# A change to a kernel

A Trainium2 kernel in Tile. Each change is traced through the code before it is run; then its result is given, and at the end why.

## The inputs

From the reference program:

~~~python
D_MODEL = 1024
BATCH = 1
SEQ = 1024
DEPTH = 1
DEC_BATCH = 1
DEC_SEQ = 64
PAST_LEN = 1024
CHUNK = 64
N_PREV_CHUNKS = 8
BAND_PAST = N_PREV_CHUNKS * CHUNK
BAND = BAND_PAST + CHUNK
HEAD_DIM = 64
H_A = 8
H_B = 8
WIDTH_A = H_A * HEAD_DIM
WIDTH_B = H_B * HEAD_DIM
MIX_WIDTH = WIDTH_A + WIDTH_B
IN_COLS = 3 * WIDTH_A + 3 * WIDTH_B + H_B
REL_CLIP = 128
Q_BLOCK = 128
N_MEM = 256
H_M = 4
HEAD_DIM_M = D_MODEL // H_M
D_FF = 2816
CONV_W = 3
EPS = 1e-6
kernel_name = "hybrid_chunk_band_fox_stream_step"
_drawn_inputs = setup_inputs
def setup_inputs(seed: int = 0) -> dict:
    key = jax.random.key(seed)
    ks = jax.random.split(key, 32)
    f32 = jnp.float32
    L = DEPTH
    la = min(BAND_PAST, PAST_LEN)
    def nrm(k, shape, scale=1.0):
        return jax.random.normal(k, shape, f32) * scale
    def gain(k, shape):
        return 1.0 + 0.1 * nrm(k, shape)
    return {
        'x_prompt': nrm(ks[0], (BATCH, SEQ, D_MODEL)),
        'x_sample': nrm(ks[1], (DEC_BATCH, DEC_SEQ, D_MODEL)),
        'cache_a_k': nrm(ks[2], (L, DEC_BATCH, la, H_A, HEAD_DIM)),
        'cache_a_v': nrm(ks[3], (L, DEC_BATCH, la, H_A, HEAD_DIM)),
        'cache_b_k': nrm(ks[4], (L, DEC_BATCH, PAST_LEN, H_B, HEAD_DIM)),
        'cache_b_v': nrm(ks[5], (L, DEC_BATCH, PAST_LEN, H_B, HEAD_DIM)),
        'cache_b_logf': jax.nn.log_sigmoid(3.0 + nrm(ks[6], (L, DEC_BATCH, PAST_LEN, H_B))),
        'cache_mem_k': nrm(ks[7], (L, DEC_BATCH, N_MEM, H_M, HEAD_DIM_M)),
        'cache_mem_v': nrm(ks[8], (L, DEC_BATCH, N_MEM, H_M, HEAD_DIM_M)),
        'state_conv': nrm(ks[9], (L, DEC_BATCH, CONV_W - 1, D_FF)),
        'mem_prompt': nrm(ks[10], (BATCH, N_MEM, D_MODEL)),
        'w_in': nrm(ks[11], (L, D_MODEL, IN_COLS), D_MODEL ** -0.5),
        'b_f': 3.0 + 0.1 * nrm(ks[12], (L, H_B)),
        'g_qa': gain(ks[13], (L, HEAD_DIM)),
        'g_ka': gain(ks[14], (L, HEAD_DIM)),
        'rel_bias': nrm(ks[15], (L, H_A, 2 * REL_CLIP + 1), 0.1),
        'g_qb': gain(ks[16], (L, HEAD_DIM)),
        'g_kb': gain(ks[17], (L, HEAD_DIM)),
        'w_o': nrm(ks[18], (L, MIX_WIDTH, D_MODEL), MIX_WIDTH ** -0.5),
        'g_norm1': gain(ks[19], (L, D_MODEL)),
        'g_norm2': gain(ks[20], (L, D_MODEL)),
        'g_mem': gain(ks[21], (L, D_MODEL)),
        'w_mq': nrm(ks[22], (L, D_MODEL, D_MODEL), D_MODEL ** -0.5),
        'w_mkv': nrm(ks[23], (L, D_MODEL, 2 * D_MODEL), D_MODEL ** -0.5),
        'g_mq': gain(ks[24], (L, HEAD_DIM_M)),
        'g_mk': gain(ks[25], (L, HEAD_DIM_M)),
        'w_mo': nrm(ks[26], (L, D_MODEL, D_MODEL), D_MODEL ** -0.5),
        'g_norm3': gain(ks[27], (L, D_MODEL)),
        'w_up': nrm(ks[28], (L, D_MODEL, 2 * D_FF), D_MODEL ** -0.5),
        'w_conv': nrm(ks[29], (L, CONV_W, D_FF), CONV_W ** -0.5),
        'b_conv': nrm(ks[30], (L, D_FF), 0.02),
        'w_down': nrm(ks[31], (L, D_FF, D_MODEL), D_FF ** -0.5),
    }
def setup_inputs(seed=0):
    import zlib
    import numpy as np
    out = dict(_drawn_inputs(seed))
    spreads = {}
    factors = {'cache_b_logf': 2.864,
     'g_qa': 7.228,
     'rel_bias': 8.0,
     'g_norm2': 4.99,
     'g_mq': 4.36,
     'b_conv': 5.477}
    for name, (base, spread) in spreads.items():
        noise = np.random.default_rng([zlib.crc32(name.encode()), seed]).standard_normal(out[name].shape)
        drawn = base * np.exp(spread * noise) if base else spread * noise
        out[name] = __import__('jax').numpy.asarray(drawn.astype(out[name].dtype))
    for name, factor in factors.items():
        out[name] = (out[name] * factor).astype(out[name].dtype)
    return out
~~~

## The kernel

This version passes the check below. Parts that the changes do not touch are left out, as marked.

~~~python
from contextlib import ExitStack
import concourse.bass as bass
import concourse.tile as tile
from concourse import mybir
from concourse._compat import with_exitstack
F32 = mybir.dt.float32
F32R = mybir.dt.float32r
ACT = mybir.ActivationFunctionType
ALU = mybir.AluOpType
AX = mybir.AxisListType
PSUM = bass.MemoryType.PSUM
DRAM = bass.MemoryType.DRAM
P = 128
T = 1024
S = 64
N = T + S
D = 1024
KT = 8
NT = T // P
# ... lines 20 to 27 left out
EPS = 1e-6
# ... lines 29 to 32 left out
H, Q = N // 2, N // 4
ROWS = (0, 4, 1, 5, 2, 6, 3, 7)
NG = NF // 2
@with_exitstack
def hybrid_step(ctx: ExitStack, tc: tile.TileContext, i: dict, o: dict):
    nc = tc.nc
    act, dve, pool, pe = nc.scalar, nc.vector, nc.gpsimd, nc.tensor
    def f32(ap):
        return ap.bitcast(F32)
    act.preload_act_table_set("natural_log_exp_and_others")
    const = ctx.enter_context(tc.tile_pool(name="const", bufs=1, side="left"))
    dram = ctx.enter_context(tc.tile_pool(name="dram", bufs=1, space=DRAM))
    ident = const.tile([P, P], F32, name="ident")
    pool.memset(ident, 0.0)
    pool.affine_select(out=ident, in_=ident, compare_op=ALU.not_equal, fill=1.0, base=0,
                       pattern=[[-1, P]], channel_multiplier=1)
    gcol = const.tile([P, 4, KT], F32, name="gcol")
    mhalf = const.tile([P, 4], F32, name="mhalf")
    dve.memset(mhalf, -0.5)
    gk = const.tile([P, 2, 64], F32, name="gk")
    gd = const.tile([P, 2, 2], F32, name="gd")
    bfb = const.tile([P, 8], F32, name="bfb")
# ... lines 55 to 61 stand in the diff
        y = pl.tile([rows, n], F32, name="rsq_y", bufs=3)
        a = pl.tile([rows, n], F32, name="rsq_a", bufs=3)
        act.activation(y, ms, ACT.Ln)
        act.activation(y, y, ACT.Exp, scale=-0.5)
        dve.tensor_tensor(a, ms, y, op=ALU.mult)
        dve.scalar_tensor_tensor(a, a, -0.5, y, op0=ALU.mult, op1=ALU.mult)
        dve.scalar_tensor_tensor(out, a, 1.5, y, op0=ALU.add, op1=ALU.mult)
# ... lines 69 to 81 stand in the diff
    wk = right.enter_context(tc.tile_pool(name="wk", bufs=1, side="right"))
    heads = ExitStack()
    wa = heads.enter_context(tc.tile_pool(name="wa", bufs=1, side="right"))
    def bank(tag):
        return ps.tile([P, 512], F32, name=tag, bufs=1 if tag in ("tq", "O") else 2)
    left = ExitStack()
    xp = left.enter_context(tc.tile_pool(name="xp", bufs=1, side="left"))
    wp = left.enter_context(tc.tile_pool(name="wp", bufs=1, side="left"))
    x2 = [xp.tile([P, KT, T], F32R, name=f"x{n}") for n in ("hi", "lo")]
    xs = xp.tile([P, KT, 2, S], F32R, name="xs")
    def load_w(p, k):
        nw = 392 if p == 0 else 384
        raw = wp.tile([P, 392], F32, name="wraw", bufs=4)
        nc.sync.dma_start(raw[:, :nw], i["w0"][k] if p == 0 else i["w1"][p - 1, k])
        return raw
    def split_w(p, k, raw):
        nw = 392 if p == 0 else 384
        hi = wp.tile([P, 392], F32R, name="whi", bufs=12)
        lo = wp.tile([P, 392], F32R, name="wlo", bufs=12)
        act.copy(hi[:, :nw], raw[:, :nw])
        e = dve if k % 2 and (p == 0 or k > 3) else pool
        e.tensor_tensor(lo[:, :nw], raw[:, :nw], f32(hi[:, :nw]), op=ALU.subtract)
        return hi, lo
    def split_x(hi, lo, raw, k, first):
        if k % 2 and first:
            pool.tensor_scalar(hi, raw, gcol[:, 0, k:k + 1], 1.0, op0=ALU.mult, op1=ALU.mult)
        else:
            act.activation(hi, raw, ACT.Copy, scale=gcol[:, 0, k:k + 1])
        dve.scalar_tensor_tensor(lo, raw, gcol[:, 0, k:k + 1], f32(hi), op0=ALU.mult, op1=ALU.subtract)
    def mem_stats():
        for t in range(2):
            xn = wk.tile([P, N], F32, name="s", bufs=4)
            nc.sync.dma_start(xn[:, :D], i["mem"][t * P:(t + 1) * P])
            act.activation(xn[:, :D], xn[:, :D], ACT.Square, scale=1.0 / 32, accum_out=msum[:, t:t + 1])
# ... lines 116 to 138 stand in the diff
            raw = f32(wk.tile([P, 4, 2, P], F32R, name=("pth", "ptl")[z], bufs=2)).rearrange("p k a t -> p k (a t)")
        else:
            raw = wk.tile([P, N], F32, name="s", bufs=4)[:, :4 * n].rearrange("p (k t) -> p k t", k=4)
        nc.sync.dma_start(raw, i["xT"][4 * z:4 * z + 4, :, c * 256:c * 256 + n].rearrange("k p t -> p k t"))
        return raw
    def split_col(c, k, raw):
        dst = [xs[:, k, a] for a in range(2)] if c == 4 else [a[:, k, c * 256:(c + 1) * 256] for a in x2]
# ... lines 146 to 155 stand in the diff
    wraws, xraws = [load_w(0, 0)], [wk.tile([P, N], F32, name="s", bufs=4)[:, :1024].rearrange("p (k t) -> p k t", k=4) for _ in range(2)]
    def load_x0(a, b):
        nc.sync.dma_start(xraws[a // 4][:, a % 4:a % 4 + b - a], i["xT"][a:b, :, 0:256].rearrange("k p t -> p k t"))
    load_x0(0, 2)
    nc.sync.dma_start(gcol, i["gcol"].rearrange("n p k -> p n k"))
    wraws.append(load_w(0, 1))
    load_x0(2, 4)
    wraws += [load_w(0, k) for k in (2, 3)]
    load_x0(4, 8)
    for k in (4, 6):
# ... lines 166 to 186 stand in the diff
        def __init__(self):
            self.kh = wa.tile([P, 2, 256], F32R, name="kh", bufs=5)
            self.kl = wa.tile([P, 2, 256], F32R, name="kl", bufs=5)
            self.v = wa.tile([P, 2, 2, 2, 64], F32R, name="v", bufs=5)
            self.q = wa.tile([P, 2, 256], F32R, name="q", bufs=2)
    groups = {}
    def squares(src, rows):
        sq = wk.tile([P, 256], F32, name="sq", bufs=2)
        act.activation(sq[:rows], src, ACT.Square, scale=0.125)
        return sq
    def qk_norm(p, sq, raw, eps_ap, rows):
        kind = p // 4
        m = wa.tile([P, 4], F32, name="m", bufs=3)
        r = wa.tile([P, 4], F32, name="r", bufs=3)
        dve.tensor_reduce(m[:rows], sq[:rows].rearrange("p (h d) -> p h d", h=4), axis=AX.X, op=ALU.add)
        qk = wa.tile([P, 4, 2, 64], F32, name="qk", bufs=2)
        if kind == 0:
            pool.tensor_scalar(m[:rows], m[:rows], eps_ap, 1.0, op0=ALU.add, op1=ALU.mult)
            pool.tensor_tensor(r[:rows], m[:rows], mhalf[:rows, 0:4], op=ALU.pow)
            pool.tensor_tensor(qk[:rows], raw[:rows, :256].rearrange("p (h o d) -> p h o d", h=4, o=1).broadcast_to([rows, 4, 2, 64]),
                               r[:rows].rearrange("p (h o d) -> p h o d", o=1, d=1).broadcast_to([rows, 4, 2, 64]), op=ALU.mult)
        else:
            dve.tensor_scalar(m[:rows], m[:rows], eps_ap, None, op0=ALU.add)
            pool.tensor_tensor(r[:rows], m[:rows], mhalf[:rows, 0:4], op=ALU.pow)
            for h in range(4):
                pool.tensor_scalar(qk[:rows, h],
                                   raw[:rows, h * 64:(h + 1) * 64].rearrange("p (o d) -> p o d", o=1).broadcast_to([rows, 2, 64]),
                                   r[:rows, h:h + 1], 1.0, op0=ALU.mult, op1=ALU.mult)
        ko = wa.tile([P, 2, 64], F32, name="ko", bufs=2)
        pool.tensor_tensor(ko[:rows], qk[:rows, 2:4].rearrange("p h a d -> p (h a d)")[:, 64:192].rearrange("p (h d) -> p h d", h=2),
                           gk[:rows, kind:kind + 1].broadcast_to([rows, 2, 64]), op=ALU.mult)
        return qk, ko.rearrange("p h d -> p (h d)")
    def gained(*items, at_once=False):
        for n, (hi, lo, src, g, rows) in enumerate(items):
            if n == 0 or not at_once:
                for h, _, s, e, _ in items if at_once else items[n:n + 1]:
                    act.activation(h, s, ACT.Copy, scale=e)
            dve.scalar_tensor_tensor(lo, src[rows], g[rows], f32(hi[rows]), op0=ALU.mult, op1=ALU.subtract)
# ... lines 225 to 242 left out
    def products(p, t):
        nw = 392 if p == 0 else 384
        pj = bank("pj")
# ... lines 246 to 249 left out
    def proj(p, t, pj):
# ... lines 251 to 253 left out
        raw = wa.tile([P, 256], F32, name="qkraw", bufs=2)
        act.copy(raw, pj[:, 0:256])
        sq = squares(pj[:, 0:256], P)
        vf = wa.tile([P, 2, 64], F32, name="vf", bufs=2)
        act.activation(vf.rearrange("p h d -> p (h d)"), pj[:, 256:384], ACT.Copy, scale=rstd1[:, t:t + 1])
        if p == 0:
            dve.scalar_tensor_tensor(flog[:, t], pj[:, 384:392], rstd1[:, t:t + 1], bfb, op0=ALU.mult, op1=ALU.add)
        qk = kflat = None
        def norm():
            nonlocal qk, kflat
            qk, kflat = qk_norm(p, sq, raw, eps1[:, t:t + 1], P)
            dve.tensor_copy(g.v[:, j, :, 0], vf)
            dve.tensor_tensor(g.v[:, j, :, 1], vf, f32(g.v[:, j, :, 0]), op=ALU.subtract)
        def turn():
            tq = bank("tq").rearrange("p (a b) -> p a b", a=4)
# ... lines 269 to 283 left out
    def proj_sample(p, subs):
        nw = 392 if p == 0 else 384
        pj = bank("pj")
# ... lines 287 to 292 left out
        sq = squares(sm[:, 0:256], S)
        vf = wa.tile([P, 2, 64], F32, name="vf", bufs=2)
        act.activation(vf[:S].rearrange("p h d -> p (h d)"), sm[:, 256:384], ACT.Copy, scale=rstd1[:S, 8:9])
        if p == 0:
            dve.scalar_tensor_tensor(flog[:S, 8], sm[:, 384:392], rstd1[:S, 8:9], bfb[:S], op0=ALU.mult, op1=ALU.add)
        qk = ko = None
        def norm():
            nonlocal qk, ko
            qk, ko = qk_norm(p, sq, sm, eps1[:S, 8:9], S)
# ... lines 302 to 310 left out
    def forget():
# ... lines 312 to 318 left out
        def logs():
            act.activation(z, fl, ACT.Abs)
            act.activation(z, z, ACT.Exp, scale=-1.0)
# ... lines 322 to 325 left out
            dve.tensor_tensor(c, c, u, op=ALU.mult)
            dve.tensor_tensor(z, z, c, op=ALU.subtract)
            dve.scalar_tensor_tensor(lf.rearrange("p t h -> p (t h)"), fl, 0.0, z, op0=ALU.min, op1=ALU.subtract)
            nc.sync.dma_start(o["logf"][0:T].rearrange("(t p) h -> p t h", p=P), lf[:, 0:NT])
            nc.sync.dma_start(o["logf"][T:N], lf[:S, NT])
        def turned(c0):
            nonlocal lt
            if c0 == 0:
                lt = wk.tile([P, N], F32, name="s", bufs=4)
            tp = bank("tq").rearrange("p (a b) -> p a b", a=4)
# ... lines 336 to 340 left out
            else:
                dve.tensor_copy(ls, tp[:8, 0, :S])
        def scan(n):
            nonlocal lt, cs
            cs = wk.tile([P, N], F32, name="s", bufs=4)
            if n == N:
                lt = wk.tile([P, N], F32, name="s", bufs=4)
                nc.sync.dma_start(lt[:8, 0:T], i["clogf"])
                dve.tensor_copy(lt[:8, T:N], ls)
            dve.tensor_tensor_scan(cs[:8, :n], lt[:8, :n], lt[:8, :n], 0.0, op0=ALU.add, op1=ALU.bypass)
            dve.tensor_scalar(lt[:8, :n], cs[:8, :n], -1.0, None, op0=ALU.mult)
            nc.sync.dma_start(negc if n == T else negs, lt[:8, :n])
        def back(n):
            tp = bank("tq").rearrange("p (a b) -> p a b", a=4)
            tf = tp.rearrange("p a b -> p (a b)")
            if n == T:
                for t in range(NT):
                    pe.transpose(tf[:, t * 8:t * 8 + 8], cs[:8, t * P:(t + 1) * P], ident[:8, :8])
                dve.tensor_copy(ctok.rearrange("p t h -> p (t h)"), tf[:, 0:64])
            else:
                pe.transpose(tf[:S, 0:8], cs[:8, T:N], ident[:8, :8])
                ev = tf[:S, 0:8].rearrange("p (q two) -> p q two", two=2)
# ... lines 363 to 370 stand in the diff
            if p < 4:
                t = wa.tile([P, T], F32, name="bias", bufs=2)[:, :640]
# ... lines 373 to 380 stand in the diff
                nc.sync.dma_start(t, negc[head:head + 1].broadcast_to([P, T]))
            bias[p, h] = t
    mixes = {}
    class Attn:
        def __init__(self, p, g, h):
            self.p, self.g, self.h = p, g, h
            self.lo = max(0, 2 * g - 4) if p < 4 else 0
        def window(self, j):
            t = 2 * self.g + j
            return (max(0, t - 4) if self.p < 4 else 0), t
        def scores(self):
            self.s = {}
            return [lambda: self.score(0), lambda: self.score(1)]
        def score(self, j):
            p, g, h = self.p, self.g, self.h
            w0, t = self.window(j)
            n = (t - w0 + 1) * P
            s = wk.tile([P, N], F32, name="s", bufs=4)
            self.s[j] = s
            if p >= 4:
                head = 2 * (p - 4) + h
                pool.tensor_scalar(s[:, :n], bias[p, h][:, :n], ctok[:, t, head:head + 1], 1.0, op0=ALU.add, op1=ALU.mult)
# ... lines 403 to 407 left out
            sp = ps.tile([P, 2, 512], F32, name="S", bufs=1).rearrange("p a b -> p (a b)")
# ... lines 409 to 416 left out
            mx = wk.tile([P, 1], F32, name="mx", bufs=4)
            sm = wk.tile([P, 1], F32, name="ssum", bufs=4)
            dve.tensor_tensor_reduce(out=s[:, :n], in0=sp[:, off:off + n], in1=b, scale=-1.0, scalar=BIG,
                                     op0=ALU.add, op1=ALU.min, accum_out=mx)
            act.activation(s[:, :n], s[:, :n], ACT.Exp, bias=mx, scale=-1.0, accum_out=sm)
            dve.reciprocal(sm, sm)
            if j or p < 4:
                pool.tensor_scalar(s[:, :n], s[:, :n], sm, 1.0, op0=ALU.mult, op1=ALU.mult)
            else:
                act.activation(s[:, :n], s[:, :n], ACT.Copy, scale=sm)
# ... lines 427 to 439 left out
        def turn(self, ch, j):
            if ch[0] not in self.pts:
                hi = wk.tile([P, 4, 2, P], F32R, name="pth", bufs=2)
                lo = wk.tile([P, 4, 2, P], F32R, name="ptl", bufs=2)
# ... lines 444 to 451 left out
            pt = bank("PT").rearrange("p (a b) -> p a b", a=4)
# ... lines 453 to 456 left out
        def sum(self, ch):
# ... lines 458 to 460 left out
            if first:
                self.op = bank("O")[:, :256].rearrange("p (a b) -> p a b", a=2)
# ... lines 463 to 469 left out
            if ch[-1] != self.last:
                return
            if h == 0:
                mixes[p, g] = wa.tile([P, 256], F32, name="mix", bufs=2)
            mix = mixes[p, g]
            tmp = wa.tile([64, 256], F32, name="otmp", bufs=2)
            of = op.rearrange("p a b -> p (a b)")
            act.copy(tmp, of[64:])
            dve.tensor_tensor(mix[h * 64:(h + 1) * 64], of[:64], tmp, op=ALU.add)
            if h == 1:
                nc.sync.dma_start(mixd[p, :, g * 256:(g + 1) * 256], mix)
    todo, late, turns, ends, extra, held = [], [], [], [], [], []
    def substeps(slow=False):
        sc = todo[0].scores() if todo else []
        va = late.pop(0).values() if late else []
        if todo:
            late.append(todo.pop(0))
        ns, ts = [x for x, _ in turns], [x for _, x in turns]
        turns.clear()
        first = held[:]
        held[:] = ts if slow else []
        r = first[:1] + ns + first[1:] + sc[:1] + ends if slow else first + sc[:1] + ends + ns
# ... lines 492 to 505 stand in the diff
            wt = nextw
        nextw, rawq = [], []
        if p:
            load_bias(p)
        for t in range(NT):
            subs = substeps(p == 0 and t < SLOW) if p or t != 1 else []
            if p == 0 and t in early:
                ahead, behind = early[t]()
                subs = subs[:t == 3] + ahead + subs[t == 3:] + behind
            if t == 0:
                subs = extra[:1] + subs[:2] + extra[1:] + subs[2:]
                extra = []
            elif forgetting:
                subs += forgetting.pop(0)
            if t % 2 == 0 and t:
                todo += [Attn(p, t // 2 - 1, h) for h in range(2)]
            if p == 0 and t < 2:
                opened = products(p, t) if t == 0 else opened
                if t:
                    pj, main = products(p, t)
                    weave([f for two in zip(opened[1], main) for f in two], subs)
                    turns += [proj(p, 0, opened[0]), proj(p, 1, pj)]
# ... lines 528 to 535 left out
            if np_:
                if t > 3:
                    nextw.append(split_w(np_, t - 4, rawq.pop(0)))
# ... lines 539 to 544 left out
        if np_:
            nextw += [split_w(np_, k, rawq.pop(0)) for k in range(4, 6)]
            extra = [lambda p=np_, k=k, w=nextw, r=rawq.pop(0): w.append(split_w(p, k, r)) for k in range(6, KT)]
# ... lines 548 to 551 left out
    mp = left.enter_context(tc.tile_pool(name="mp", bufs=1, side="left"))
    kmd = dram.tile([4, 2, P, 256], F32, name="kmd")
    vmd = dram.tile([2, P, T], F32, name="vmd")
    mem = [mp.tile([P, KT, 256], F32R, name=f"m{n}") for n in ("hi", "lo")]
    gmk = mp.tile([P, 256], F32, name="gmk")
    nc.sync.dma_start(gmk, i["g_mk"].broadcast_to([P, 256]))
    def load_mem(z):
        raw = wk.tile([P, N], F32, name="s", bufs=4)[:, :1024].rearrange("p (k t) -> p k t", k=4)
# ... lines 560 to 563 left out
        raw = mp.tile([P, 4, 256], F32, name="mwraw", bufs=2)
        nc.sync.dma_start(raw.rearrange("p k c -> p (k c)"), i["w_mkv"][n, z])
        wraw[n, z] = raw
    def split_wm(n, y):
        raw = wraw[n, y // 2][:, 2 * (y % 2):2 * (y % 2) + 2]
# ... lines 569 to 573 left out
    wraw, wm, mpj = {}, {}, {}
    def mem_piece(n, t, c):
        if c == 0:
            mpj[n, t] = bank("pj")
# ... lines 578 to 583 left out
    def mem_end(n, t):
        pj = mpj.pop((n, t))[:, :256]
        if n == 7:
            kv = wk.tile([P, 256], F32, name="sq", bufs=2)
# ... lines 588 to 592 left out
        if n < 4:
            ms = mp.tile([P, 1], F32, name="mms", bufs=2)
            r = mp.tile([P, 1], F32, name="mr", bufs=2)
            sq = wk.tile([P, 256], F32, name="sq", bufs=2)
            act.activation(sq, pj, ACT.Square, scale=1.0 / 16, accum_out=ms)
            dve.tensor_scalar(ms, ms, emem[:, t:t + 1], None, op0=ALU.add)
            rsq(mp, ms, r, 1)
            dve.scalar_tensor_tensor(kv, pj, r, gmk, op0=ALU.mult, op1=ALU.mult)
            nc.sync.dma_start(o["mk"][rows_, cols], kv)
        else:
            act.activation(kv, pj, ACT.Copy, scale=rmem[:, t:t + 1])
# ... lines 604 to 610 left out
    def mem_turn(n, t):
        kv = kvs.pop((n, t))
        if n < 4:
            tq = bank("PT").rearrange("p (a b) -> p a b", a=4)
            for c in range(2):
                pe.transpose(tq[:, c], kv[:, c * P:(c + 1) * P], ident)
            kt = mp.tile([P, 2, P], F32, name="kt", bufs=2)
            dve.tensor_copy(kt, tq[:, 0:2])
            nc.sync.dma_start(kmd[n].rearrange("d p t -> p d t")[:, :, t * P:(t + 1) * P], kt)
    class Sample:
        def __init__(self, p):
            self.p = p
            self.ctx = 512 if p < 4 else T
            self.nc = self.ctx // 512
            self.ck, self.cv = (i["cak"], i["cav"]) if p < 4 else (i["cbk"], i["cbv"])
        def load(self):
            p, n = self.p, self.ctx + S
            self.qd = mq.tile([S, 4, P], F32, name="sqd", bufs=2)
            nc.sync.dma_start(self.qd.rearrange("t h d -> t (h d)"), sqk[p])
            self.vraw = mq.tile([S, 2, 64], F32, name="svn", bufs=2)
            nc.sync.dma_start(self.vraw.rearrange("t h d -> t (h d)"), sv[p])
            b = self.s = wk.tile([P, N], F32, name="s", bufs=4)
# ... lines 633 to 639 stand in the diff
            for h in range(2):
                raw = mq.tile([P, T], F32, name="kraw", bufs=3)[:, :self.ctx]
                nc.sync.dma_start(raw, self.ck[2 * (p % 4) + h])
                self.kraw.append(raw)
            for c in range(self.nc):
                raw = mq.tile([P, 4, 2, 64], F32, name="vraw", bufs=3)
                self.loaded = nc.sync.dma_start(raw.rearrange("p k h d -> p (k h d)"), self.cv[p % 4, c])
                self.craw.append(raw)
        def prep(self):
            p = self.p
            self.vn = mq.tile([S, 2, 2, 64], F32R, name="svh", bufs=2)
            dve.tensor_copy(self.vn[:, :, 0], self.vraw)
            pool.tensor_tensor(self.vn[:, :, 1], self.vraw, f32(self.vn[:, :, 0]), op=ALU.subtract)
            tq = bank("tq").rearrange("p (a b) -> p a b", a=4)
            for x in range(4):
                pe.transpose(tq[:, x, :S], self.qd[:, x], ident[:S, :S])
            self.z = zq[SAMPLES.index(p) % 2]
            self.q = self.z[:, 0:4:3]
            self.kn = [mq.tile([P, 2, S], F32R, name=f"skn{x}", bufs=2) for x in range(2)]
            gained((self.q, self.z[64:, 0:4:3], tq[:, 0:2, :S], gd[:, p // 4, 0:1], LOWER),
                   (self.kn[0], self.kn[1], tq[:, 2:4, :S], gd[:, p // 4, 1:2], ALL))
            if p >= 4:
                b = self.s
                pool.tensor_scalar(b, b, stok[:, p - 4:p - 3], 1.0, op0=ALU.add, op1=ALU.mult)
                for h in range(2):
                    r = slice(h * S, h * S + S)
                    pool.affine_select(out=b[r, T:N], in_=b[r, T:N], compare_op=ALU.is_ge, fill=NEG, base=0,
                                       pattern=[[-1, S]], channel_multiplier=1)
        def splitk(self, h):
            k = self.kraw.pop(0)
# ... lines 670 to 676 left out
        def splitv(self):
            for c in range(self.nc):
                raw = self.craw.pop(0)
# ... lines 680 to 683 left out
        def score(self):
            n, b = self.ctx, self.s
            mx = wk.tile([P, 2], F32, name="smx", bufs=2)
            sp = ps.tile([P, 2, 512], F32, name="S", bufs=1)
            sn = bank("tq").rearrange("p (a b) -> p a b", a=4)
# ... lines 689 to 696 left out
            dve.tensor_tensor_reduce(out=b[:, :n], in0=sf[:, :n], in1=b[:, :n], scale=-1.0, scalar=BIG,
                                     op0=ALU.add, op1=ALU.min, accum_out=mx[:, 0:1])
            dve.tensor_tensor_reduce(out=b[:, n:n + S], in0=sn[:, 0, :S], in1=b[:, n:n + S], scale=-1.0, scalar=BIG,
                                     op0=ALU.add, op1=ALU.min, accum_out=mx[:, 1:2])
            n += S
            m1 = wk.tile([P, 1], F32, name="mx", bufs=4)
            sm = wk.tile([P, 1], F32, name="ssum", bufs=4)
            dve.tensor_tensor(m1, mx[:, 0:1], mx[:, 1:2], op=ALU.min)
            act.activation(b[:, :n], b[:, :n], ACT.Exp, bias=m1, scale=-1.0, accum_out=sm)
            self.r = sm
            dve.reciprocal(sm, sm)
        def turn(self, c):
# ... lines 709 to 712 left out
            pt = bank("PT").rearrange("p (a b) -> p a b", a=4)
            hi = wk.tile([P, 4, 2, P], F32R, name="pth", bufs=2)[:, :, c % 2]
            lo = wk.tile([P, 4, 2, P], F32R, name="ptl", bufs=2)[:, :, c % 2]
# ... lines 716 to 720 left out
        def sum(self, c):
# ... lines 722 to 730 left out
            if last:
                t = wk.tile([P, 64], F32, name="st", bufs=2)
                self.u = wk.tile([P, 64], F32, name="su", bufs=2)
                for h in range(2):
                    r = slice(h * S, h * S + S)
                    act.activation(t[r], self.op[r, h * P + 64:h * P + P], ACT.Copy, scale=self.r[r])
                    dve.scalar_tensor_tensor(self.u[r], self.op[r, h * P:h * P + 64], self.r[r], t[r], op0=ALU.mult, op1=ALU.add)
        def out(self):
            tq = bank("PT").rearrange("p (a b) -> p a b", a=4)
# ... lines 740 to 743 left out
    line = []
# ... lines 745 to 778 left out
    zq = [mq.tile([P, 4, S], F32R, name=f"sq{x}") for x in range(2)]
# ... lines 780 to 786 left out
    srcs = [i[n][m][:, 4 * c:4 * c + 4] for n, ms in (("w_o", range(8)), ("w_mq", range(8)), ("w_mo", ROWS), ("w_mo", ROWS)) for m in ms for c in range(2)]
    class Stream:
# ... lines 789 to 792 left out
                raw = self.pl.tile([P, 4, P], F32, name="raw", bufs=3)
                nc.sync.dma_start(raw, srcs[self.n + len(self.raws)])
                self.raws.append(raw)
        def upto(self, n):
            while self.n < min(n, len(srcs)):
                raw = self.raws.pop(0)
# ... lines 799 to 805 left out
        def done(self, j):
            self.tiles.pop(j)
# ... lines 808 to 820 left out
    class Product:
# ... lines 822 to 824 left out
        def out(self):
            if self.t is None:
                self.t = bank(self.tag)
# ... lines 828 to 830 left out
    def parts(pl, name):
        return [[pl.tile([P, N + 4], F32R, name=f"{name}{x}{k}")[:, :N] for k in range(KT)] for x in range(2)]
# ... lines 833 to 866 left out
    for x in range(len(samples) + 1):
# ... lines 868 to 887 left out
        elif ha:
            main = pieces[4:] + [f for two in zip(split[1], first[1].pieces) for f in two]
# ... lines 890 to 898 left out
    for k in range(KT):
        act.copy(mixr[0][k][:, T:N], smix[:, k])
        dve.tensor_tensor(mixr[1][k][:, T:N], smix[:, k], f32(mixr[0][k][:, T:N]), op=ALU.subtract)
    rest.close()
    right.close()
    x1d = dram.tile([8, P, N], F32, name="x1d")
    xd = dram.tile([8, P, N], F32, name="x2d")
    hb = ctx.enter_context(tc.tile_pool(name="hb", bufs=1, side="right"))
    pl = ctx.enter_context(tc.tile_pool(name="pl", bufs=1, side="right"))
# ... lines 908 to 912 left out
    def tmp(tag, shape):
        if tag in ("vSh", "vSl"):
            return pl.tile([P, 2, Q], F32R, name=tag)[:, :, :shape[2]]
        return pl.tile(shape, F32R, name=tag, bufs=BUFS.get(tag, 1))
    def row(tag, n=384):
        shape = [P, 2, 384] if tag in ("qhi", "qlo", "sq", "pth", "ptl") else [P, 2, Q if tag in ("vSh", "vSl") else 256]
        return f32(tmp(tag, shape)).rearrange("p a b -> p (a b)")[:, :n]
# ... lines 920 to 924 left out
    def project(j, x, order, firsts, res, out, nxt, gi, accs, after):
        acc = [row(tag) for tag in accs]
        for n, (m, c) in enumerate(order):
            c0, cn = CHUNKS[c]
            xr = row(("qhi", "pth", "qhi", "ptl", "sq")[n % 5], 768)
# ... lines 930 to 936 left out
            else:
                g = Product(j + 2 * m, x, c, c == 2, "PT" if firsts and n < 4 else "pj")
# ... lines 939 to 943 left out
            act.activation(hi, xo, ACT.Copy, scale=gcol[:, gi, m:m + 1])
            dve.scalar_tensor_tensor(lo, xo, gcol[:, gi, m:m + 1], f32(hi), op0=ALU.mult, op1=ALU.subtract)
            if m == 0:
                act.activation(acc[c][:, :cn], xo, ACT.Square, scale=1.0 / 32)
            else:
                sq = row("qlo", cn)
                act.activation(sq, xo, ACT.Square, scale=1.0 / 32)
                pool.tensor_tensor(acc[c][:, :cn], acc[c][:, :cn], sq, op=ALU.add)
# ... lines 952 to 956 left out
    h2 = [[t[:, k] for k in range(KT)] for t in (hq.tile([P, KT, N], F32R, name=x) for x in ("hhi", "hlo"))]
    def after_o(c, acc):
        c0, cn = CHUNKS[c]
        st = bank("PT").rearrange("p (t z) -> p t z", z=2)
        for t in range(3):
            rows = min(P, cn - t * P)
            pe.matmul(st[:rows, t], acc[:, t * P:t * P + rows], ones[:, 0:2], start=True, stop=True)
            dve.tensor_scalar(e2[:rows, 3 * c + t:3 * c + t + 1], st[:rows, t, 0:1], EPS, EPS, op0=ALU.add, op1=ALU.mult)
# ... lines 965 to 969 left out
    dve.tensor_scalar(gq, gq, 1.0 / 16, None, op0=ALU.mult)
# ... lines 971 to 986 left out
    def split_kv(h, what):
        raw = kvraw.pop((h, what))
# ... lines 989 to 991 left out
    class Mem:
# ... lines 993 to 997 left out
        def query(self):
            self.q = [tmp(x, [P, 2, 384]) for x in ("qhi", "qlo")]
            self.sq = f32(tmp("sq", [P, 2, 384]))
            h, cn = self.h, self.cn
            r = []
            for d in range(2):
                g = Product(16 + 4 * h + 2 * d, h2, self.c, self.c == 2)
                def end(d=d, g=g):
                    g = g.t[:, :cn]
                    act.activation(self.q[0][:, d, :cn], g, ACT.Copy, scale=gq[:, d:d + 1])
                    dve.scalar_tensor_tensor(self.q[1][:, d, :cn], g, gq[:, d:d + 1], f32(self.q[0][:, d, :cn]),
                                             op0=ALU.mult, op1=ALU.subtract)
                    act.activation(self.sq[:, d, :cn], g, ACT.Square, scale=1.0 / 16)
                    if d:
                        pool.tensor_tensor(self.sq[:, 0, :cn], self.sq[:, 0, :cn], self.sq[:, 1, :cn], op=ALU.add)
                r += g.pieces[:-1] + [lambda g=g, end=end: (g.pieces[-1](), end())]
            return r
        def norm(self):
            st = bank("PT").rearrange("p (t z) -> p t z", z=2)
            ms = pl.tile([P, 3], F32, name="ms", bufs=2)
            self.r = pl.tile([P, 3], F32, name="r", bufs=2)
            for t, rows in enumerate(self.rows):
                pe.matmul(st[:rows, t], self.sq[:, 0, t * P:t * P + rows], ones[:, 0:2], start=True, stop=True)
            if self.rows[2] < P:
                dve.memset(ms, 1.0)
                dve.tensor_tensor(ms[:, 0:2], st[:, 0:2, 0], e2[:, 3 * self.c:3 * self.c + 2], op=ALU.add)
                dve.tensor_tensor(ms[:S, 2:3], st[:S, 2, 0:1], e2[:S, 8:9], op=ALU.add)
            else:
                dve.tensor_tensor(ms, st[:, 0:3, 0], e2[:, 3 * self.c:3 * self.c + 3], op=ALU.add)
            rsq(pl, ms, self.r, 3)
        def score(self, t):
            if t == 0:
                self.sp = ps.tile([P, 2, 512], F32, name="S", bufs=1)
                self.s, self.sps = {}, {}
            sp = self.sp[:, t, :256] if t < 2 else bank("O")[:, :256]
# ... lines 1033 to 1043 left out
        def soft(self, t):
# ... lines 1045 to 1048 left out
            dve.tensor_scalar(mx[:rows], mx[:rows], r, -1.0, op0=ALU.mult, op1=ALU.mult)
            act.activation(s[:rows], sp[:rows], ACT.Exp, bias=mx[:rows], scale=r, accum_out=sm[:rows])
            dve.reciprocal(sm[:rows], sm[:rows])
            pool.tensor_scalar(s[:rows], s[:rows], sm[:rows], 1.0, op0=ALU.mult, op1=ALU.mult)
        def turn(self, t):
            if t == 0:
                self.pts = [bank("PT") for _ in range(2)]
# ... lines 1056 to 1063 left out
        def value(self, d):
            op = bank(("O", "tq")[d])
# ... lines 1066 to 1120 left out
    def like(ap, src):
        return ap if len(src.shape) == 2 else halves(ap)
    def long_row(tag):
        return row(tag, 768)[:, :H]
    def evict_mo(m, z, q0, q1, src, x):
# ... lines 1126 to 1128 left out
        if m == ROWS[0]:
            if accs[z] is None:
                accs[z] = long_row(("sq", "pth")[z])
            act.activation(accs[z][:, q0:q1], x, ACT.Square, scale=1.0 / 32)
        else:
            sq = long_row("qlo")[:, :q1 - q0]
            act.activation(sq, x, ACT.Square, scale=1.0 / 32)
            (dve if z and m == ROWS[-1] else pool).tensor_tensor(accs[z][:, q0:q1], accs[z][:, q0:q1], sq, op=ALU.add)
# ... lines 1137 to 1139 left out
    def gained_parts(m, hi, lo, x):
        act.activation(hi, x, ACT.Copy, scale=g3[m])
        dve.scalar_tensor_tensor(lo, x, g3[m], f32(hi), op0=ALU.mult, op1=ALU.subtract)
# ... lines 1143 to 1160 left out
    ps = ctx.enter_context(tc.tile_pool(name="ps2", bufs=1, space=PSUM, reuse_waits="tile"))
    class Slots:
        def __init__(self, makers):
            self.free = [(m, None) for m in makers]
        def take(self):
            make, x = self.free.pop(0)
# ... lines 1167 to 1170 left out
    def norm3(z):
# ... lines 1172 to 1175 left out
        rs[z] = long_row(("ptl", "sq")[z])
        dve.tensor_scalar(halves(a), both(w), EPS, None, op0=ALU.add)
        act.activation(y, a, ACT.Ln)
        act.activation(y, y, ACT.Exp, scale=-0.5)
        dve.tensor_tensor(a, a, y, op=ALU.mult)
        dve.scalar_tensor_tensor(a, a, -0.5, y, op0=ALU.mult, op1=ALU.mult)
        dve.scalar_tensor_tensor(rs[z], a, 1.5, y, op0=ALU.add, op1=ALU.mult)
# ... lines 1183 to 1186 left out
        return stream.pl.tile([P, 4, P], F32 if tag == "raw" else F32R, name=tag, bufs=3 if tag == "raw" else 4).rearrange("p k c -> p (k c)")
# ... lines 1188 to 1199 left out
    def load_more():
        while raws.free and loads:
            n, q = loads.pop(0)
# ... lines 1203 to 1230 left out
    def product(key, what, a, k, rights, begin, end):
# ... lines 1232 to 1236 left out
        for z in range(2):
            for j in range(k):
                for x, (p, b) in enumerate(SPLIT):
                    pe.matmul(w[:, z, :Q], a(p, j), rights[j][b][:, z * Q:z * Q + Q],
                              start=fresh and begin and j == 0 and x == 0, stop=final and end and j == k - 1 and x == 2, skip_group_check=True)
# ... lines 1242 to 1247 left out
    def t_sums(m, x):
        j = m % 4
        if m < 4:
            t = t12[j] = f32(pl.tile([P, 2, Q], F32R, name=("vSh", "vSl")[j % 2])).rearrange("p a b -> p (a b)")
            dve.scalar_tensor_tensor(t, x, g3[m], told[j], op0=ALU.mult, op1=ALU.subtract)
            two_parts(*quarter_of("12", j), t)
        else:
            t = t12[j]
            dve.scalar_tensor_tensor(t, x, g3[m], t, op0=ALU.mult, op1=ALU.subtract)
# ... lines 1257 to 1263 left out
    for n, m in enumerate(ROWS):
        x = long_row("qhi")
        nc.sync.dma_start(x, x1d[m, :, H:N])
# ... lines 1267 to 1278 left out
    gr = late_left.enter_context(tc.tile_pool(name="gr", bufs=1, side="left", reuse_waits="tile"))
    tsum["M7"] = [tuple(gr.tile([P, H], F32R, name=f"t3{j}{p}")[:, :H] for p in range(2)) for j in range(4)]
    gps, ts = ([gr.tile([P, N + 4], F32, name=f"{x}{z}") for z in range(2)] for x in ("gp", "t"))
# ... lines 1282 to 1297 left out
    ad = dram.tile([NF, P, N], F32, name="ad")
    SEGMENTS = (((0, H, 2),), ((0, T - H, 2), (T - H, H, 4)))
    def add(out, w, t, op=ALU.add):
        dve.tensor_tensor(halves(out), both(w), halves(t), op=op)
    class Gate:
# ... lines 1303 to 1305 left out
        def into(self, r, z, w, t):
# ... lines 1307 to 1310 left out
            if t is None:
                add(gp[:, 2:2 + H], w, rs[0], ALU.mult)
            elif z == 0:
                add(gp[:, 2:2 + H], w, t)
            else:
# ... lines 1316 to 1318 left out
                dve.tensor_tensor(gp[:, T + 4:N + 4], w[:, 1, T - H - Q:Q], t[:, T - H:H], op=ALU.add)
# ... lines 1320 to 1322 left out
        def conv(self, r):
            f, gp, t = self.f[r], gps[r], ts[r]
            for z in range(2):
                if r == 0 or z:
                    for a, b, s in SEGMENTS[z]:
                        dst = gp[:, z * H + a + s:z * H + b + s]
                        dve.tensor_tensor(dst, dst, rs[z][:, a:b], op=ALU.mult)
            pool.tensor_copy(cv[:, f, 0:2], gp[:, T:T + 2])
            pool.tensor_copy(cv[:, f, 2:4], gp[:, N + 2:N + 4])
            act.activation(t[:, 0:N + 2], gp[:, 0:N + 2], ACT.Identity, scale=cw[:, f, 0:1], bias=cw[:, f, 3:4])
            for j in range(1, 3):
                dve.scalar_tensor_tensor(t[:, 0:N + 2], gp[:, j:N + 2 + j], cw[:, f, j:j + 1], t[:, 0:N + 2],
                                         op0=ALU.mult, op1=ALU.add)
            act.activation(t[:, 0:N + 2], t[:, 0:N + 2], ACT.Silu)
            for z in range(2):
                for a, b, s in SEGMENTS[z]:
                    dst = t[:, z * H + a + s - 2:z * H + b + s - 2]
                    dve.tensor_tensor(dst, dst, rs[z][:, a:b], op=ALU.mult)
    gates = [Gate(n) for n in range(0, NF, 2)]
    kept = {}
    def value(gate, r, z, w, t):
        g = ts[r]
        for a, b, s in SEGMENTS[z]:
            dst = g[:, z * H + a + s - 2:z * H + b + s - 2]
            if w is not None:
                add(dst, w, dst, ALU.mult)
            else:
                dve.tensor_tensor(dst, t[:, a:b], dst, op=ALU.mult)
            nc.sync.dma_start(ad[gate.f[r], :, z * H + a:z * H + b], dst)
    def finish(n, what, w):
# ... lines 1353 to 1358 left out
        t = kept.pop((n, other), None)
# ... lines 1360 to 1368 left out
        if what != "M7":
            wides.give(chains.pop((n, CHAIN[what])))
    prepared = 3
    for g, (n, what) in enumerate(order):
        hi_lo = ops.pop((n, what))
# ... lines 1374 to 1388 left out
    tall = [gp.rearrange("p (z c) -> p z c", z=2)[:, z, :H] for gp in gps + ts for z in range(2)]
# ... lines 1390 to 1401 left out
    sums = [row("qlo", 768)[:, :512], row("qlo", 768)[:, :512]] + [row(x, 768)[:, :512] for x in ("pth", "ptl", "sq")]
    sums += [f32(flat(x)) for x in ("vSh", "vSl", "vPh", "vPl", "kSh", "kSl")]
# ... lines 1404 to 1408 left out
    def load_sum(f):
        s = 2 * NG + f
        downs[s, "A21"] = sums[f]
        nc.sync.dma_start(sums[f], i["w_down"][f, :, 512:1024])
    def load_a():
        while loads:
# ... lines 1415 to 1420 left out
            loads.pop(0)
# ... lines 1422 to 1426 left out
    def sum_down(s):
# ... lines 1428 to 1431 left out
        S = sums[f]
        a = {x: downs.pop((s, x)) for x in NEEDS[what]}
# ... lines 1434 to 1439 left out
        for x in ("A22",) if what == "M5" else ("A11",) if what == "M3" else ():
            raws.give(a.pop(x))
    def prepare_down(s):
# ... lines 1443 to 1445 left out
        S = sums[f]
# ... lines 1447 to 1497 left out
    for s, (what, f) in enumerate(steps):
# ... lines 1499 to 1514 left out
        for m in range(4):
            two = [(x, z) for x in ((s,) if f < NG - 2 else (s, s + 1)) for z in range(2)]
            for x, z in sorted(two, key=lambda v: v[1]) if m == 3 and what == "M4" else two:
                la, ra = down_ops[x]
                first, final = steps[x][1] == 0, steps[x][1] == NG - 1
                if True:
                    for y, (p, b) in enumerate(SPLIT):
                        pe.matmul(ws[m][:, z, :Q], la[p][:, m * P:(m + 1) * P], ra[b][:, z * Q:z * Q + Q],
                                  start=first and y == 0 and what in opening, stop=final and y == 2 and what in closing, skip_group_check=True)
            if f == NG - 2:
                finish_down(what, m, ws[m])
        for x in ((s,) if f < NG - 2 else (s, s + 1)):
            la, ra = down_ops.pop(x)
# ... lines 1528 to 1534 left out
        for _ in range(len(later[what]) and 1):
            later[what].pop(0)()
# ... lines 1537 to 1554 left out
def _pack(x):
    import numpy as np
    a = {k: np.asarray(v) for k, v in x.items()}
    xn = np.concatenate([a["x_prompt"][0], a["x_sample"][0]], 0)
    r = {"xn": xn, "xT": xn.T.reshape(8, 128, 1088)}
# ... lines 1560 to 1571 left out
    r["table"] = np.pad(a["rel_bias"][0], ((0, 0), (0, 512)), mode="edge")[:, ::-1]
# ... lines 1573 to 1608 left out
def kernel(**inputs):
# ... lines 1610 to 1616 left out
    for name, a in packed.items():
        arrays[f"in_{name}_dram"] = a
        i[name] = nc.dram_tensor(f"in_{name}_dram", a.shape, _mybir.dt.from_np(a.dtype), kind="ExternalInput").ap()
    for name, shape in _OUTS.items():
        o[name] = nc.dram_tensor(f"out_{name}_dram", shape, _mybir.dt.float32, kind="ExternalOutput").ap()
# ... lines 1622 to 1625 left out
~~~

## The check

Each version is built for the chip and then run in the instruction-level simulator with its race detector on. The run must end, and the outputs must be finite and agree with the reference within bounds. A version can fail by a data race, a semaphore race, a deadlock, NaN or inf, wrong values, a read of memory that it has not written, or a refusal by the build. The simulator fills memory that was never written with NaN and refuses most reads of bytes that still belong to an earlier tile. Tile gives a tile its slot at its first write; tiles of one tag take their slots in the order in which the code first writes them, while other ready work may be reordered; a deadlock over slots is found when the kernel is built.

## Change 1, to the kernel above

~~~diff
--- before.py
+++ after.py
@@ -55,7 +55,7 @@
     mixd = dram.tile([8, P, T], F32, name="mixd")
     sqk = dram.tile([8, S, 512], F32, name="sqk")
     sv = dram.tile([8, S, P], F32, name="sv")
-    rows = dram.tile([8, P, 769], F32, name="rows")
+    rows = dram.tile([8, S, 769], F32, name="rows")
     negc = dram.tile([8, T], F32, name="negc")
     negs = dram.tile([8, N], F32, name="negs")
     def rsq(pl, ms, out, n, rows=P):
@@ -69,13 +69,13 @@
     small = ctx.enter_context(tc.tile_pool(name="small", bufs=1, side="left"))
     rstd1 = small.tile([P, 9], F32, name="rstd1")
     eps1 = small.tile([P, 9], F32, name="eps1")
-    ssq = small.tile([P, 9], F32, name="ssq")
+    two = small.tile([P, 2], F32, name="two")
     flog = small.tile([P, 9, 8], F32, name="flog")
     ctok = small.tile([P, NT, 8], F32, name="ctok")
     stok = small.tile([P, 4], F32, name="stok")
     msum, rmem, emem = (small.tile([P, 2], F32, name=x) for x in ("msum", "rmem", "emem"))
     dve.memset(flog, 0.0)
-    dve.memset(ssq, 1.0)
+    dve.memset(two, 1.0)
     right = ExitStack()
     banks = ExitStack()
     ps = banks.enter_context(tc.tile_pool(name="ps", bufs=1, space=PSUM))
@@ -116,23 +116,25 @@
         dve.tensor_scalar(msum, msum, EPS, None, op0=ALU.add)
         rsq(wk, msum, rmem, 2)
         dve.tensor_scalar(emem, msum, EPS, None, op0=ALU.mult)
-    xns = {}
-    def load_stats(t):
-        rows = P if t < NT else S
-        xn = xns[t] = wk.tile([P, N], F32, name="s", bufs=4)
-        nc.sync.dma_start(xn[:rows, :D], i["xn"][t * P:t * P + rows])
-    def stats(t):
-        rows = P if t < NT else S
-        if t not in xns:
-            load_stats(t)
-        xn = xns.pop(t)
-        act.activation(xn[:rows, :D], xn[:rows, :D], ACT.Square, scale=1.0 / 32, accum_out=ssq[:rows, t:t + 1])
-    def stats_end(t0, t1):
-        ms = wk.tile([P, 9], F32, name="ms1", bufs=2)
-        n = t1 - t0
-        dve.tensor_scalar(ms[:, :n], ssq[:, t0:t1], EPS, None, op0=ALU.add)
-        rsq(wk, ms[:, :n], rstd1[:, t0:t1], n)
-        dve.tensor_scalar(eps1[:, t0:t1], ms[:, :n], EPS, None, op0=ALU.mult)
+    sums = {}
+    def square(c, z, raw):
+        sums[c, z] = raw
+        act.activation(raw, raw, ACT.Square, scale=1.0 / 32)
+    def stats(c):
+        n, rows = (2, P) if c < 4 else (1, S)
+        st = bank("PT")[:, :4].rearrange("p (t z) -> p t z", z=2)
+        for z in range(2):
+            sq = sums.pop((c, z))
+            for k in range(4):
+                for t in range(n):
+                    pe.matmul(st[:rows, t], sq[:, k, t * rows:t * rows + rows], two, start=z + k + t == 0,
+                              stop=z == 1 and k == 3 and t == n - 1, skip_group_check=True)
+        ms = wk.tile([P, 2], F32, name="ms1", bufs=2)
+        if rows < P:
+            dve.memset(ms, 1.0)
+        dve.tensor_scalar(ms[:rows, :n], st[:rows, :n, 0], EPS, None, op0=ALU.add)
+        rsq(wk, ms[:, :n], rstd1[:, 2 * c:2 * c + n], n)
+        dve.tensor_scalar(eps1[:, 2 * c:2 * c + n], ms[:, :n], EPS, None, op0=ALU.mult)
     def load_x(c, z):
         n = 256 if c < 4 else S
         if c in (1, 2):
@@ -146,10 +148,10 @@
         split_x(*dst, raw[:, k % 4], k, c == 0)
     def columns(c, z, raw=None):
         raw = raw or load_x(c, z)
-        return [lambda k=k: split_col(c, k, raw) for k in range(4 * z, 4 * z + 4)]
+        return [lambda k=k: split_col(c, k, raw) for k in range(4 * z, 4 * z + 4)] + [lambda: square(c, z, raw)]
     def load_rows(p):
         for head in range(2 * p, 2 * p + 2):
-            nc.sync.dma_start(rows[head], i["table"][head:head + 1].broadcast_to([P, 769]))
+            nc.sync.dma_start(rows[head], i["table"][head:head + 1].broadcast_to([S, 769]))
     warm = bank("tq")
     for _ in range(WARM):
         pe.transpose(warm[:, :P], ident, ident)
@@ -166,21 +168,19 @@
         raw = wa.tile([P, T], F32, name="bias", bufs=2)[:, :784].rearrange("p (k c) -> p k c", k=2)
         nc.sync.dma_start(raw, i["w0"][k:k + 2].rearrange("k p c -> p k c"))
         wraws += [raw[:, 0], raw[:, 1]]
-    for t in range(2):
-        load_stats(t)
     xraws += [load_x(1, z) for z in range(2)]
     wt = []
     for k in range(KT):
         wt.append(split_w(0, k, wraws[k]))
         split_col(0, k, xraws[k // 4])
+    for z in range(2):
+        square(0, z, xraws[z])
     nc.sync.dma_start(bfb, i["b_f"].broadcast_to([P, 8]))
     for d in range(2):
         nc.sync.dma_start(gd[d * 64:(d + 1) * 64], i["gqkT"])
     for kind in range(2):
         nc.sync.dma_start(gk[:, kind], i["gqk"][kind, 1:2].broadcast_to([P, 64]))
     xraws += [load_x(2, z) for z in range(2)]
-    for t in (2, 3):
-        load_stats(t)
     load_rows(0)
     ramp = [len(nc.cur_bb.bb.instructions)]
     class Group:
@@ -363,8 +363,8 @@
                 dve.tensor_copy(stok[0:S], ev[:, :, 0])
                 act.copy(stok[S:P], ev[:, :, 1])
         return [[logs]] + [[lambda a=a: turned(a)] for a in (0, 4, 8)] + [[lambda: scan(T)], [lambda: back(T), lambda: scan(N)], [lambda: back(N)]]
-    def toeplitz(head, q, n, c=0):
-        return bass.AP(rows.tensor, rows.offset + head * P * 769 + 128 + 769 * c, [[768, q], [1, n]])
+    def toeplitz(head, n):
+        return bass.AP(rows.tensor, rows.offset + head * S * 769 + 128, [[768, S], [1, n]])
     bias = {}
     def load_bias(p):
         for h in range(2):
@@ -373,8 +373,8 @@
                 head = 2 * p + h
                 dve.memset(t[0:64, 576:640], NEG)
                 dve.memset(t[64:128, 0:64], NEG)
-                nc.sync.dma_start(t[0:64, 0:576], toeplitz(head, 64, 576))
-                nc.sync.dma_start(t[64:128, 64:640], toeplitz(head, 64, 576, 64))
+                nc.sync.dma_start(t[0:64, 0:576], toeplitz(head, 576))
+                nc.sync.dma_start(t[64:128, 64:640], toeplitz(head, 576))
             else:
                 t = wa.tile([P, T], F32, name="bias", bufs=2)
                 head = 2 * (p - 4) + h
@@ -492,14 +492,14 @@
         r += va[:1] + sc[1:] + va[1:-1] + ([] if slow else ts)
         ends[:] = va[-1:]
         return [f for f in r if f]
-    def norms(*ts):
-        return [lambda t=t: stats(t) for t in ts] + [lambda: stats_end(ts[0], ts[-1] + 1)]
     def scale_gain():
         dve.tensor_scalar(gd[:, :, 0], gd[:, :, 0], 0.125, None, op0=ALU.mult)
-    early = {1: lambda: (norms(0, 1) + columns(1, 0, xraws[2]), []),
-             2: lambda: (columns(1, 1, xraws[3]), [scale_gain] + norms(2, 3) + columns(2, 0, xraws[4]) + [lambda: load_bias(0)]),
-             3: lambda: (columns(2, 1, xraws[5]), norms(4, 5)), 4: lambda: ([], columns(3, 0)), 5: lambda: ([], columns(3, 1) + norms(6)),
-             6: lambda: ([], norms(7, 8) + columns(4, 0) + columns(4, 1))}
+    def norms(c):
+        return [lambda: stats(c)]
+    early = {1: lambda: (norms(0) + columns(1, 0, xraws[2]), []),
+             2: lambda: (columns(1, 1, xraws[3]), norms(1) + [scale_gain] + columns(2, 0, xraws[4]) + [lambda: load_bias(0)]),
+             3: lambda: (columns(2, 1, xraws[5]), norms(2)), 4: lambda: ([], columns(3, 0)), 5: lambda: ([], columns(3, 1) + norms(3)),
+             6: lambda: ([], columns(4, 0) + columns(4, 1) + norms(4))}
     forgetting = []
     for p, np_ in zip(PAIRS, PAIRS[1:] + (None,)):
         if p:
@@ -633,7 +633,7 @@
             for h in range(2):
                 r = slice(h * S, h * S + S)
                 if p < 4:
-                    nc.sync.dma_start(b[r, :n], toeplitz(2 * p + h, S, n))
+                    nc.sync.dma_start(b[r, :n], toeplitz(2 * p + h, n))
                 else:
                     nc.sync.dma_start(b[r, :n], negs[2 * (p - 4) + h:2 * (p - 4) + h + 1].broadcast_to([S, n]))
             self.kraw, self.craw, self.kc, self.vc = [], [], {}, []
~~~

### Trace

1. The hunks in order.
- `rows` in DRAM shrinks from [8,128,769] to [8,64,769].
- `ssq` [128,9] is replaced by `two` [128,2], memset to 1.0 on VectorE.
- `load_stats`, `stats(t)` and `stats_end` go. New: `square` (ScalarE Square in place on the raw x tile) and `stats(c)` (matmuls into a "PT" bank, tag `ms1` now [128,2], writes to `rstd1` and `eps1`).
- `columns` gains a trailing `square(c, z, raw)`.
- `load_rows` broadcasts to 64 rows.
- Four `load_stats` calls on tag "s" are removed; `square(0, z, ...)` is added after the first k loop.
- `toeplitz` loses `q` and `c`; the head stride is 64·769.
- The two bias loads and the sample bias load use the new signature.
- `early` is rescheduled with `norms(c)`.

2. Toeplitz values. All rows of `rows[head]` hold the same table row. Element (r, j) sits at 128 + 768r + j = 769r + (128 + j − r), that is row r, column 128 + j − r. For r in 0..63 and j in 0..575 the column runs from 65 to 703, inside 769. The old second load added 769·64, moving to rows 64..127 at the same columns, which hold the same data. The values are unchanged.

3. Toeplitz bounds. The last element is 128 + 768·63 + 575 = 49087, below 64·769 = 49216. The sample load runs only for `p < 4`, with n = 512 + 64 = 576, the same extent. `load_rows` writes all 64 rows of a head, so every byte read is written. Is one DRAM source read twice a hazard? Both accesses are reads.

4. The sum of squares. `raw` is [128 features, 4 k, n tokens]. Square with scale 1/32 gives x²/1024. `matmul(st[:rows, t], sq[:, k, t*rows:...], two)` contracts over the 128 feature partitions: lhsT is [128, rows], rhs [128, 2], output [rows, 2]. Over z = 0,1 and k = 0..3 this sums 1024 features, the mean square per token. Token tile 2c + t matches columns c·256 + t·128. For c = 4, `rstd1[:, 8:9]` takes the sample tokens. `split_x` applies the gain to hi and lo only, so `raw` stays ungained, as `xn` was.

5. Accumulation bits. Two regions, columns 0:2 (t=0) and 2:4 (t=1), share one bank. Does the second lack a clean start? The Trainium skill, page "PSUM — Partial Sum Buffer", states that a first matmul clears the written bits of the whole bank over the quadrants it writes, and that later groups on disjoint columns then overwrite. Trip z=0,k=0,t=0 has start: it clears all four quadrants and sets columns 0:2. Trip z=0,k=0,t=1 finds columns 2:4 clear and overwrites. Trip z=1,k=0 accumulates on both; z=1,k=3,t=1 is last. For c = 4 only quadrants 0 and 1 are cleared and written, and only `st[:64, :1, 0]` is read. The page warns against a second start in the bank; `start=z + k + t == 0` is true once, and the tile owns its bank.

6. Operand legality. For c = 0, 3, 4 `sq` is an F32 view of an "s" tile and `two` is F32. For c = 1, 2 `sq` is an F32 bitcast of an F32R tile, so both operands reach the matmul as F32. The views have dim 0 as partitions and a unit inner step: `p k (a t)` gives [128,4,256]; c = 4 gives [128,4,64]. The output is PSUM, fp32, 2 columns, the form of `after_o`. The VectorE read has one PSUM input. `two` is written before any use.

7. Rows 64..127 for c = 4. `rsq` is called with all 128 rows. `dve.memset(ms, 1.0)` fills the tile first, so Ln sees 1.0 there, and `eps1[:, 8]` reads written bytes. For c < 4 both columns are written on all partitions.

8. In-place square against the splits. `square` overwrites `raw` after four `split_col` readers on ScalarE, VectorE and GpSimd. It is last in the `columns` list, and for c = 0 it follows the k loop. These are pool tiles, so Tile draws the write-after-read edges. `weave` is left out; list order is taken from the printed lists.

9. `sums.pop` order. t=1: `norms(0)` follows both `square(0, z)`. t=2: ahead holds square(1,1), behind starts with `stats(1)`; square(1,0) ran at t=1. t=3: square(2,1) ahead, `stats(2)` behind, square(2,0) at t=2. t=5: square(3,1) then `stats(3)`. t=6: both squares, then `stats(4)`. Every key exists when popped.

10. Is `rstd1` written before it is read? `proj(p, t)` reads `rstd1[:, t]` at the end of trip t. Tiles 0,1 come at t=1, inside `weave` before the two `proj` calls. Tiles 2,3 come at t=2, in behind, where old `norms(2, 3)` stood. Tiles 4,5 come at t=3, and 6,7 at t=5, earlier than the old 7. Tile 8 comes at t=6, now after the columns but in the same trip. No reader moves ahead of its writer.

11. Tags "pth" and "ptl", 2 slots each. c=1 and c=2 each take one of each, filling them. They now live until `stats(1)` (t=2) and `stats(2)` (t=3). The first `Attn` objects join `todo` at t=2 after `substeps`. At t=3 `va` is empty, since `late` was empty, so only scores run. At t=4 the first `values()` can call `turn`, which allocates "pth". Both stats precede that in trace order, and they depend on nothing from attention.

12. Tag "s", 4 slots. `xraws[0:2]` hold two until `stats(0)` at t=1; the removed `load_stats` tiles free the others. The (3,0) tile is allocated in `early[4]()` and now lives until `stats(3)` at t=5. Count at t=5: (3,0), (3,1), and two score tiles from `substeps`. Scores of head 0 (t=3) are consumed by turns at t=4. Scores of head 1 (t=4) take two slots, with (3,0) third in sequence before them. At t=5, (3,1) is loaded first: live are (3,0), two head-1 scores, (3,1), exactly 4. The t=5 scores need the head-1 tiles, whose turns run at t=5.

13. Does that close a cycle? Order at t=5: score(0), then `va[:1]`, then score(1). Score(0) needs a slot while four are live; the head-1 tiles are released by turns traced later on TensorE, behind score(0)'s matmuls. For p < 4 the first write of `s` is the VectorE reduce, not a matmul. So the turns' transposes can run while that reduce waits: they need a "PT" bank, not an "s" slot, and square(3,1) and `stats(3)` need no "s" slot either. No hard cycle follows. At t=6, (4,0) and (4,1) load first and `stats(4)` releases both without needing "s". The removed `stats(6)`, `stats(7)`, `stats(8)` tiles lower the count. Where `mem_stats` and `forget` are called is left out.

14. Tag "PT", 2 banks. `stats` opens, fills and evacuates its bank within one call, and Tile serialises same-bank access across engines. Space only shrinks.

15. Weighing. Values, bounds, accumulation bits and write-before-read all close on printed lines. The riskiest new access is the t=1 region accumulating without its own start, closed by the single `start=z + k + t == 0`. The remaining exposure is slot pressure on "s" at t=5, which shows no forced cycle. The version is expected to pass.

Verdict before the run: it passes the check (chance of passing: 77 in 100).

### Result

The version passed the check. It also gave the right result on a Trainium2 chip.

## Why change 1 passed

A near version deadlocked:

~~~text
DeadlockException: Deadlock detected!
Tile bias_1230 (needed by I-1231, InstMemset from kernel.py::375) is waiting for a slot of tag 'bias' (without tag= or offset=, a tile's tag is its name) of pool 'wa' (bufs=2); all of that tag's slots are held by bias_420, bias_425.
Tile s_909 (needed by I-910, InstActivation from kernel.py::123) is waiting for a slot of tag 's' (without tag= or offset=, a tile's tag is its name) of pool 'wk' (bufs=4); all of that tag's slots are held by s_811, s_813, s_841, s_876.
[cut]
~~~

From that version to this one:

~~~diff
--- before.py
+++ after.py
@@ -119,7 +119,6 @@
     sums = {}
     def square(c, z, raw):
-        n = raw.shape[1] * raw.shape[2]
-        sq = sums[c, z] = wk.tile([P, N], F32, name="s", bufs=4)[:, :n].rearrange("p (k t) -> p k t", k=4)
-        act.activation(sq, raw, ACT.Square, scale=1.0 / 32)
+        sums[c, z] = raw
+        act.activation(raw, raw, ACT.Square, scale=1.0 / 32)
     def stats(c):
         n, rows = (2, P) if c < 4 else (1, S)
~~~

The easiest break was slot pressure on tag "s" of pool `wk`, `bufs=4`. The near version's `square` took a fresh tile, `sq = sums[c, z] = wk.tile([P, N], F32, name="s", bufs=4)`. For c = 0, 3 and 4 the raw tile is also on "s", so each call needed a second slot, and `stats(c)` keeps both squares of a column until its matmuls have read them.

The message shows `s_909`, needed by the activation I-910, waiting while `s_811`, `s_813`, `s_841` and `s_876` hold all four slots. It does not say what those hold; likely raw x tiles and score tiles whose release lies behind that activation in trace order. The `bias_1230` wait is likely downstream: `bias_420` and `bias_425` are likely the bias tiles of an earlier pair, which are freed only when the last of that pair's stalled scores has read them. The message is cut.

The rule comes from the check's description: a tile gets its slot at first write, and tiles of one tag are first written in code order. The near version's `sq` waited on a slot that later work frees.

The passing lines are `sums[c, z] = raw` and `act.activation(raw, raw, ACT.Square, scale=1.0 / 32)`. They allocate nothing; Tile orders the overwrite after the `split_col` readers, and `stats` needs only a "PT" bank, `ms1` and `rsq` tiles to free `raw`.

The trace in hindsight. Steps 12 and 13 decided it: the squares and `stats` need no new "s" slot. Step 5 also holds, with one start per bank.

Step 9 holds at "square(1,0) ran at t=1": `columns(1, 0, xraws[2])` stands in the ahead list of `early[1]`. 

Steps 8, 10, 11, 12 and 13 rested on left-out lines: `weave`, `values()`, parts of the `score` body, and the call sites of `mem_stats` and `forget`. The count "exactly 4" in step 12 is therefore a guess. The pass settles the slot doubt at t=5; the chip run settles steps 5 and 6.

To carry over. When a change lengthens the life of tiles on a tag with few slots, or adds an allocation on it, count the live tiles at the busiest trip and check that the work which frees them needs no further slot of that tag.
